# A change to a kernel

A Trainium2 kernel in raw Bass. Each change is traced through the code before it is run; then its result is given, and at the end why.

## The inputs

From the reference program:

~~~python
D_MODEL = 2048
BATCH = 1
SEQ = 256
DEPTH = 1
DEC_BATCH = 8
DEC_SEQ = 1
PAST_LEN = 2048
PAGE_SIZE = 128
D_MIX = D_MODEL
W_LRU = D_MIX // 2
W_SSD = D_MIX - W_LRU
LRU_HEADS = 16
LRU_BLOCK = W_LRU // LRU_HEADS
LRU_C = 8.0
SSD_HEAD_DIM = 64
SSD_HEADS = W_SSD // SSD_HEAD_DIM
SSD_GROUPS = 2
SSD_HPG = SSD_HEADS // SSD_GROUPS
SSD_STATE = 128
SSD_CHUNK = 128
CONV_W = 4
SSD_CONV_DIM = W_SSD + 2 * SSD_GROUPS * SSD_STATE
IN_COLS = 2 * W_LRU + W_SSD + SSD_CONV_DIM + SSD_HEADS
D_FF = 5632
N_MOD = 9
EPS = 1e-6
kernel_name = "hymba_style_rglru_ssd_macaron_decoder_step"
~~~

The reference program's inputs, by name, type and shape:

~~~text
x_prompt: float32 [1, 256, 2048]
x_sample: float32 [8, 1, 2048]
c_prompt: float32 [1, 2048]
c_sample: float32 [8, 2048]
state_lru_h: float32 [1, 8, 1024]
state_lru_conv: float32 [1, 8, 3, 1024]
state_ssm: float32 [1, 8, 16, 64, 128]
state_ssd_conv: float32 [1, 8, 3, 1536]
w_ada: float32 [1, 2048, 18432]
b_ada: float32 [1, 18432]
g_ffn1: float32 [1, 2048]
w_up1: float32 [1, 2048, 11264]
w_down1: float32 [1, 5632, 2048]
g_mix: float32 [1, 2048]
w_in: float32 [1, 2048, 4624]
lru_conv_w: float32 [1, 4, 1024]
lru_conv_b: float32 [1, 1024]
lru_wa: float32 [1, 16, 64, 64]
lru_ba: float32 [1, 1024]
lru_wi: float32 [1, 16, 64, 64]
lru_bi: float32 [1, 1024]
lru_lambda: float32 [1, 1024]
ssd_conv_w: float32 [1, 4, 1536]
ssd_conv_b: float32 [1, 1536]
ssd_dt_bias: float32 [1, 16]
ssd_A_log: float32 [1, 16]
ssd_D: float32 [1, 16]
ssd_norm_g: float32 [1, 1024]
w_out: float32 [1, 2048, 2048]
g_ffn2: float32 [1, 2048]
w_up2: float32 [1, 2048, 11264]
w_down2: float32 [1, 5632, 2048]
w_ada_f: float32 [2048, 4096]
b_ada_f: float32 [4096]
g_final: float32 [2048]
~~~

## The kernel

This version passes the check below. Parts that the changes do not touch are left out, as marked.

~~~python
from contextlib import ExitStack
import concourse.bass as bass
from concourse import mybir
F32 = mybir.dt.float32
F32R = mybir.dt.float32r
ALU = mybir.AluOpType
ACT = mybir.ActivationFunctionType
AX_X = mybir.AxisListType.X
P = 128
D = 2048
KD = D // P
NT = 256
NB = 8
COLS = NT + NB
FF = 5632
KF = FF // P
NCHUNK = 2
KC = KF // NCHUNK
UPS = KC // 2
QS = KD // 4
UNITS = QS * UPS
DNS = KD // 2
W = 1024
KW = W // P
# ... lines 25 to 28 left out
KX = CONV_C // P
IN_COLS = 2 * W + W + CONV_C + NHEAD
EPS = 1e-6
PAIR = 256
# ... lines 33 to 36 left out
SH1, SC1, G1, SH2, SC2, G2, SH3, SC3, G3, SHF, SCF = range(11)
S_FF1 = 0
S_XBC = S_FF1 + NCHUNK * (UPS + DNS)
# ... lines 40 to 44 left out
S_END = S_FF2 + NCHUNK * (UPS + DNS)
# ... lines 46 to 89 left out
        self.eng, self.sem, self.n = eng, sem, 0
# ... lines 91 to 96 left out
    def link(self, ins):
        self.add(ins)
        self.wait()
def build(nc, ins, outs):
    with ExitStack() as ctx:
        def sb(name, shape, dt=F32):
            return ctx.enter_context(nc.sbuf_tensor(name, shape, dt))
        def sem(name):
            return ctx.enter_context(nc.semaphore(name))
# ... lines 106 to 112 left out
        mods = sb("mods", [P, 11, KD, 9])
        gain = sb("gain", [P, KD, 9])
        ident = sb("ident", [P, P])
        tri = sb("tri", [P, P])
        ones = sb("ones", [P, P])
        cT = sb("cT", [P, KD, 32])
        eps = sb("eps", [P, 1])
        rstd = sb("rstd", [P, COLS])
        sumsq = sb("sumsq", [P, 2, COLS])
        part = sb("part", [P, 2, COLS])
        part2 = sb("part2", [P, 2, COLS])
        samp = sb("samp", [P, KD, NB])
        silu_g = sb("silu_g", [P, 2, COLS])
        ntile = sb("ntile", [P, 4, NT])
# ... lines 127 to 132 left out
        def layout(entries):
            at, made = base, []
            for name, shape, dt in entries:
                made.append(nc.alloc_sbuf_tensor_at(name, shape, dt, offset=at))
                size = 4
                for n in shape[1:]:
                    size *= n
                at += -(-size // 32) * 32
            assert at <= base + room, (entries[0][0], at - base, room)
            return made
        ada, act_hi, act_lo = layout([
            ("ada", [P, 4, D], F32), ("act_hi", [P, KC, COLS], F32R), ("act_lo", [P, KC, COLS], F32R)])
        ada_sum = outcol[:, 0:512]
        _, first, rowbuf = layout([
            ("ada_s", [P, 4, D], F32), ("first", [P, 4, D], F32), ("rowbuf", [P, E_TILES, P], F32)])
        xrows = raw[:, 2:4, :]
        latebuf = mods[:, 5:11, :, :].rearrange("p a k r -> p (a k r)")[
# ... lines 150 to 157 stand in the diff
            ("xbc", [P, KX, COLS], F32),
            ("out_l", [P, KW, COLS], F32),
            ("cin", [P, 2, 2, CPAD], F32), ("cfull", [P, 2, COUT], F32),
            ("cval", [P, 2, COLS], F32),
            ("xdt", [P, W], F32), ("xdec", [P, W], F32), ("btok", [P, 2, P], F32),
# ... lines 163 to 171 left out
            ("dts_f", [P, KW, NB], F32), ("dcs_f", [P, KW, NB], F32), ("xsdt", [P, KW, NB], F32),
# ... lines 173 to 182 left out
        main = ctx.enter_context(nc.psum_tensor("main", [P, 4, 512], F32))
        b4, b5, b6, b7 = (ctx.enter_context(nc.psum_tensor(f"b{n}", [P, 512], F32))
# ... lines 185 to 191 left out
        drained = [sem("drained_even"), sem("drained_odd")]
        ada_used, ada_copied = sem("ada_used"), sem("ada_copied")
        ada_turned, mod_ready = sem("ada_turned"), sem("mod_ready")
# ... lines 195 to 200 left out
        sumsq_ready, sumsq_spread, std_ready = sem("sumsq_ready"), sem("sumsq_spread"), sem("std_ready")
        aff_ready, hhi_ready, h_ready = sem("aff_ready"), sem("hhi_ready"), sem("h_ready")
# ... lines 203 to 215 left out
            sem(n) for n in ("gate_made", "gate_taken", "decay_tanh", "decay_ready", "sqrt_ready",
                             "hl_ready", "out_l_ready", "ix_ready"))
        col_spread, spread_done = sem("col_spread"), sem("spread_done")
        st_in = [sem(f"st_in{i}") for i in range(4)]
        st_out = [sem(f"st_out{i}") for i in range(4)]
# ... lines 221 to 228 stand in the diff
        w_in = ins["w_in"][0].rearrange("(k p) n -> p k n", p=P)
        w_out = ins["w_out"][0].rearrange("(k p) n -> p k n", p=P)
        w_ada = ins["w_ada"][0].rearrange("(k p) n -> p k n", p=P)
        w_ada_f = ins["w_ada_f"].rearrange("(k p) n -> p k n", p=P)
        ssm_in = ins["state_ssm"][0].rearrange("b (t q) p n -> t (q p) b n", q=2)
# ... lines 234 to 241 left out
        g_of = {n: smallcol(n, KD) for n in ("g_ffn1", "g_mix", "g_ffn2", "g_final")}
        plan = []
        def ffn_plan(f, s, e, o):
            for c in range(NCHUNK):
                if (f, c) == (0, 0):
                    s, e, o = s + UPS, e + UNITS, o + UNITS
                else:
                    plan.append(("up", s, UPS, 1, e, o, (f, c)))
                    s, e, o = s + UPS, e + UPS, o + UPS
                plan.append(("down", s, DNS // 2, 2, e, o, (f, c)))
                s, e, o = s + DNS, e + DNS // 2, o + DNS // 2
            return s, e, o
        s, e, o = ffn_plan(0, 0, 0, 0)
        assert s == S_XBC
        plan.append(("xbc", S_XBC, 1, 1, e, o, 0))
        plan.append(("dt", S_DT, 1, 1, e + 1, o + 1, None))
        e, o = e + 2, o + 1
        for what, n, at in (("xbc", KX // 4 - 1, S_DT + 1), ("lru", S_Z - S_LRU, S_LRU),
                            ("z", S_OUT - S_Z, S_Z), ("out", S_FF2 - S_OUT, S_OUT)):
            for t in range(n):
                plan.append((what, at + t, 1, 1, e, o, t + (what == "xbc")))
# ... lines 263 to 268 stand in the diff
            for n, count in enumerate(counts):
                per_step[at + n] = count
        step_of = [0] * 8 + [n // 4 for n in range(40)]
        products_at, vec_ends = {}, {}
        for s in sorted(per_step):
# ... lines 274 to 291 left out
            stream_landed.append(slot_landed[n % 4])
        E_DT = [g[4] for g in plan if g[0] == "dt"][0]
        XBC_AT = [(g[1], g[4], g[5]) for g in plan if g[0] == "xbc"]
        Z_AT = [(g[1], g[4], g[5]) for g in plan if g[0] == "z"]
        XL_AT = [(g[1], g[4]) for g in plan if g[0] == "lru"]
# ... lines 297 to 304 stand in the diff
            for i in range(seg[2]):
                yield i, i == seg[2] - 1
        def at_step(seg, i, k):
            kind, s0_, _, per, e0, o0, _ = seg
            s = i * per + (s0_ + k)
            if kind == "down":
                return s, i * (per // 2) + (e0 + (k + 1) // 2), i * (per // 2) + (o0 + k // 2), k % 2
            return s, i * per + (e0 + k), i * per + (o0 + k), 0
        def last_kind(n):
            return PIECE_KIND[plan[n + 1][0]] if n + 1 < len(plan) else None
        def differs(n):
            return last_kind(n) != PIECE_KIND[plan[n][0]]
        def unit_source(seg, i, k, j):
            kind, _, _, per, _, _, what = seg
# ... lines 319 to 347 left out
        def windows(r):
            return cin[:, r, :, SAMP0:SAMP0 + NB * CW].rearrange("p j (b w) -> p j b w", w=CW)
# ... lines 350 to 353 left out
        def cin_filled(idx):
            _, par, before = pair_of_conv(idx)
            return drained[par], before + 1
        def conv_params(idx, j):
            if idx < 6:
                t = 2 * idx + j
                return (lambda w: smallcol("ssd_conv_w", 1, w * KX + t)), smallcol("ssd_conv_b", 1, t)
            t = 2 * (idx - 6) + j
            return (lambda w: smallcol("lru_conv_w", 1, w * KW + t)), smallcol("lru_conv_b", 1, t)
        def row_copies(eng, copies, landed):
# ... lines 364 to 369 stand in the diff
        FIRST_PIECES = {0: (0,), 3: (1, 2, 3)}
        LATE_COPIES = [c for c in ROW_COPIES if c[2] >= E_TILES]
        def unit_pieces(u):
            for v in (2 * u + 3, 2 * u + 4):
                if v > 3:
                    yield (v // 8, v % 8, "full") if v < 2 * UNITS else (UPS, v - 2 * UNITS, "down")
        block = ctx.enter_context(nc.Block())
        @block.sync
        def _(sp):
            def ada_load(a):
                vec, k = divmod(a, KD)
                sp.wait_ge(ada_used, a - 3)
                if vec >= SHF:
                    src = w_ada_f[:, k, (vec - SHF) * D:(vec - SHF + 1) * D]
                else:
                    src = w_ada[:, k, vec * D:(vec + 1) * D]
                sp.dma_start(ada[:, k % 4, :], src).then_inc(ada_landed[k % 4], 16)
            row_copies(sp, [c for c in ROW_COPIES if c[2] < C_TILES], c_rows)
            for i in range(8):
                for v in range(2):
                    sp.dma_start(quarter_slot(i)[:, v], quarter_columns(0, i, v)).then_inc(
                        (ada_landed, first_landed)[i // 4][i % 4], 16)
            for u in range(UNITS):
                if u == 2:
                    sp.wait_ge(rows_turned, 2 + KD // 2)
                n = u - 4
                if 0 <= n < 40:
                    sp.wait_ge(ada_used, n + (5 if n >= 4 else 1))
                    q, i = stream(n)
                    if q is None:
                        sp.dma_start(ada[:, n % 4, :], w_ada[:, i, G1 * D:(G1 + 1) * D]).then_inc(ada_landed[n % 4], 16)
                    else:
                        for v in range(2):
                            sp.dma_start(quarter_slot(n % 4)[:, v], quarter_columns(q, i, v)).then_inc(ada_landed[n % 4], 16)
                if u >= 4:
                    sp.wait_ge(lo_done, 2 * u - 6)
                for g, src in enumerate(quarter_unit(u)):
                    dst = raw[:, u % 4, g * PIECE:(g + 1) * PIECE].rearrange("p (k n) -> p k n", k=4)
                    sp.dma_start(dst, src).then_inc((w_landed, u_landed)[g][u % 4], 16)
# ... lines 409 to 411 left out
            for n, seg in enumerate(plan):
                kind, s_first, _, per, _, _, what = seg
                for i, _ in turns(seg):
                    for k in range(per):
                        s = at_step(seg, i, k)[0]
                        for j in range(4):
                            sp.wait_ge(lo_done, s * 8 + (2 * j - 6))
# ... lines 419 to 421 left out
                            sp.dma_start(dst, unit_source(seg, i, k, j)).then_inc(w_landed[j], 16)
                            if j == 2:
                                for a in loads_at.get(s, ()):
                                    if a == G3 * KD:
                                        sp.wait_ge(h_ready, 3 * KD)
# ... lines 427 to 437 stand in the diff
                sp.wait_ge(st_out[i], 16 * 4)
            sp.wait_ge(stored, 16 * (len(OUT_COPIES) + 1 + 5))
        @block.gpsimd
        def _(pool):
            ch = Chain(pool, pool_chain)
            ch.link(pool.memset(ident[:, :], 0.0))
            ch.link(pool.affine_select(out=ident[:, :], in_=ident[:, :], compare_op=ALU.not_equal,
                                       fill=1.0, base=0, pattern=[[-1, P]], channel_multiplier=1))
            ch.link(pool.memset(ones[:, :], 1.0))
            pool.memset(eps[:, :], EPS)
            pool.memset(cT[:, :, :], 0.0)
            pool.affine_select(out=tri[:, :], in_=ones[:, :], compare_op=ALU.is_ge, fill=0.0,
                               base=0, pattern=[[1, P]], channel_multiplier=-1).then_inc(consts_ready, 1)
            pool.wait_ge(piece_used, 8 * S_XBC)
# ... lines 452 to 455 left out
            def history(idx):
                name, t, kk = ("state_ssd_conv", 2 * idx, KX) if idx < 6 else \
# ... lines 458 to 465 left out
            def capture(idx):
                kk, t, a, b = (KX, 2 * idx, "ssd_conv_prompt", "ssd_conv_sample") if idx < 6 else \
# ... lines 468 to 514 left out
        def _(act):
            ch = Chain(act, act_chain)
            A = nc.scalar.activation
            def hi_piece(s, m, kind):
# ... lines 519 to 522 left out
                A(split_view(w_hi, m, kind), raw_piece(m, kind), ACT.Copy).then_inc(hi_done, 1)
# ... lines 524 to 531 left out
            def ada_copy(vec):
                act.wait_ge(ada_used, vec * KD + KD)
                A(ada_sum[:, :], (b7 if vec == G1 else b4)[:, :], ACT.Copy).then_inc(ada_copied, 1)
            def quarter_copy(q):
                act.wait_ge(ada_used, 8 + UPS * q if q == 0 else 8 + UPS * (q - 1) + 8)
                A(ada_sum[:, 0:PAIR], b4[:, 0:PAIR], ACT.Copy).then_inc(ada_copied, 1)
            def quarter_hi(q, inserts):
                ks = slice(4 * q, 4 * q + 4)
                act.wait_ge(aff_ready, 5 * q + 1)
                A(h_hi[:, ks, NT:COLS], samp[:, ks, :], ACT.Copy).then_inc(hhi_ready, 1)
                for kk in range(4):
                    act.wait_ge(aff_ready, 5 * q + 2 + kk)
                    A(h_hi[:, 4 * q + kk, 0:NT], ntile[:, kk, :], ACT.Identity,
                      bias=mods[:, SH1, 4 * q + kk, 0:1]).then_inc(hhi_ready, 1)
                    for m in inserts.get(kk, ()):
                        hi_piece(0, m, "full")
            def norm_std(n, width):
                act.wait_ge(sumsq_spread, n)
                A(rstd[:, :], b6[:, 0:COLS], ACT.Sqrt, bias=eps[:, 0:1], scale=1.0 / width).then_inc(std_ready, 1)
            def norm_hi(shift, a0, s, inserts):
                act.wait_ge(aff_ready, a0 + 1)
                A(h_hi[:, :, NT:COLS], samp[:, :, :], ACT.Copy).then_inc(hhi_ready, 1)
                for k in range(KD):
                    act.wait_ge(aff_ready, a0 + 2 + k)
                    A(h_hi[:, k, 0:NT], ntile[:, k % 4, :], ACT.Identity,
                      bias=mods[:, shift, k, 0:1]).then_inc(hhi_ready, 1)
# ... lines 558 to 565 left out
            for b in range(KD // 2):
# ... lines 567 to 570 left out
                A((part, part2)[b % 2][:, :, :], x[:, 2 * b:2 * b + 2, :], ACT.Square).then_inc(square_made, 1)
# ... lines 572 to 574 left out
            def conv_first(idx):
# ... lines 576 to 589 left out
                for j in range(2):
                    w, b = conv_params(idx, j)
                    A(cfull[:, j, :], cin[:, r, j, 0:COUT], ACT.Identity, bias=b,
                      scale=w(0)).then_inc(conv0_ready, 1)
# ... lines 594 to 601 left out
            def gate_tanh(t):
# ... lines 603 to 605 left out
                for gt, bank in ((0, b4), (1, b7)):
                    A(th[:, gt, t % 2, :], bank[:, 0:COLS], ACT.Tanh, bias=half_b[:, gt, t:t + 1],
                      scale=0.5).then_inc(gate_taken, 1)
# ... lines 609 to 623 left out
            def act_tasks(kind, t, j):
# ... lines 625 to 635 left out
                if kind == "xbc":
# ... lines 637 to 648 left out
                    if u == 9:
# ... lines 650 to 652 left out
                        A(sp4[0:NB, 0:NHEAD], dA[0:NB, 2, :], ACT.Exp).then_inc(decl_ready, 1)
                if kind in ("lru", "z"):
# ... lines 655 to 661 left out
                    if r == 2:
                        for g in range(2):
                            act.wait_ge(st_made, 1)
                            A(s0t[:, g * 512:(g + 1) * 512], (b5, b6)[g][:, :], ACT.Copy).then_inc(st_placed, 1)
                    if r == 3:
                        act.wait_ge(st_made, 2)
                        for g in range(2):
                            A(s0[:, 4 * g:4 * g + 4, :], (b5, b6)[g][:, :].rearrange("p (t n) -> p t n", n=P),
                              ACT.Copy).then_inc(st_placed, 1)
# ... lines 671 to 674 left out
                if kind == "lru":
# ... lines 676 to 679 left out
                    if j == 3:
# ... lines 681 to 683 left out
                        for h in range(2):
                            by = lam2[:, 1, 2 * t + h:2 * t + h + 1]
                            A(aa[:, h, :], th[:, 0, h, :], ACT.Exp, bias=by, scale=by).then_inc(decay_ready, 1)
                        for h in range(2):
                            by = lam2[:, 0, 2 * t + h:2 * t + h + 1]
                            act.wait_ge(decay_ready, 2 * t + h + 1)
                            A(th[:, 0, h, :], th[:, 0, h, :], ACT.Tanh, bias=by, scale=by).then_inc(decay_tanh, 1)
                        act.wait_ge(decay_tanh, 2 * (t + 1))
                        A(th[:, 0, :, :], th[:, 0, :, :], ACT.Sqrt, scale=0.25).then_inc(sqrt_ready, 1)
                if (kind == "lru" and j == 0 and t) or (kind == "z" and u == 0):
# ... lines 694 to 697 left out
                    A(gel[:, :, :], main[:, 2:4, 0:COLS], ACT.Gelu_apprx_tanh).then_inc(drained[1], 1)
                if kind == "lru" and j < 2:
                    spread_copy(2 * t + j, (spread_b, spread_c)[j][:, :, :])
                if kind == "z" and u == 7:
                    act.wait_ge(piece_used, 8 * S_OUT - 2)
                    for k in range(4):
                        A(h_hi[:, k, :], out_l[:, k, :], ACT.Copy).then_inc(hhi_ready, 1)
                if kind == "z" and u in Z_SLOTS:
# ... lines 706 to 711 left out
                    A(silu_g[:, :, :], main[:, 2 * par:2 * par + 2, 0:COLS], ACT.Tanh, scale=0.5).then_inc(z_tanh, 1)
                if kind == "z" and u == 7:
                    norm_std(3, W)
                    for k in range(4, KW):
                        A(h_hi[:, k, :], out_l[:, k, :], ACT.Copy).then_inc(hhi_ready, 1)
                    act.wait_ge(piece_used, 8 * S_OUT)
                    for k in range(KW):
                        act.wait_ge(aff_ready, N2 + k + 1)
                        A(h_hi[:, KW + k, :], xbc[:, k, :], ACT.Copy).then_inc(hhi_ready, 1)
                if kind == "out":
                    if u == 2:
                        act.wait_ge(out_turned, 2)
                        A(outrow[:, 0:4, :], b5[:, :].rearrange("p (a n) -> p a n", n=P), ACT.Copy)
                        A(outrow[:, 4, :], b6[:, 0:P], ACT.Copy).then_inc(out_rows_ready, 1)
# ... lines 726 to 737 left out
            for u in range(UNITS):
# ... lines 739 to 746 left out
                if q == 0:
                    act.wait_ge(piece_used, 2 * u + 1)
                    A(acc_g[:, two, :], main[:, 0:2, 0:COLS], ACT.Copy).then_inc(drained[0], 1)
                    act.wait_ge(piece_used, 2 * u + 2)
                    A(acc_u[:, two, :], main[:, 2:4, 0:COLS], ACT.Copy).then_inc(drained[1], 1)
# ... lines 752 to 759 left out
                if q == QS - 1:
                    act.wait_ge(drained[0], u + 1)
                    act.wait_ge(act_ready, pair)
                    A(silu_g[:, :, :], acc_g[:, two, :], ACT.Silu).then_inc(silu_made, 1)
            for n, seg in enumerate(plan):
                kind, s_first, count, per, _, _, what = seg
                nxt = last_kind(n)
                for i, last in turns(seg):
                    for k in range(per):
                        s, e_, o_, par = at_step(seg, i, k)
                        follows = nxt if last and k == per - 1 else PIECE_KIND[kind]
                        for j in range(4):
                            pieces_ahead(s, j, PIECE_KIND[kind], follows)
                            if kind == "up" and j == 1:
                                act.wait_ge(piece_used, s * 8 + 4)
                                act.wait_ge(drained[1], o_)
                                A(silu_g[:, :, :], main[:, 0:2, 0:COLS], ACT.Silu).then_inc(drained[0], 1)
                            if j == 1 and s in vec_ends:
# ... lines 778 to 802 stand in the diff
            TT, TS, STT = dve.tensor_tensor, dve.tensor_scalar, dve.scalar_tensor_tensor
            def lo_piece(s, m, kind):
                v = s * 8 + m
                dve.wait_ge(hi_done, v + 1)
                TT(split_view(w_lo, m, kind), raw_piece(m, kind),
                   split_view(w_hi, m, kind).bitcast(F32), ALU.subtract).then_inc(lo_done, 1)
            def pieces_ahead(s, j, kind, nxt):
                for m in (2 * j + 3, 2 * j + 4):
                    if m == 3 and s in NORM_STEPS:
                        continue
                    if m == 10 and s + 1 in NORM_STEPS:
                        continue
                    if m < 8:
                        lo_piece(s, m, kind)
                    elif nxt is not None:
                        lo_piece(s + 1, m - 8, nxt)
            def mod_place(vec):
                dve.wait_ge(ada_turned, vec + 3)
                src = (b7 if vec == G1 else b4)[:, :].rearrange("p (q j r) -> p q j r", q=4, j=4)[:, :, :, 0:9]
                dst = mods[:, vec:vec + 1, :, :].rearrange("p a (j q) r -> p (a q) j r", q=4)
                bias = smallcol("b_ada", KD, vec * KD).rearrange(
# ... lines 824 to 826 left out
                ins_.then_inc(mod_ready, 1)
            def quarter_place(q):
                dve.wait_ge(ada_turned, q + 1)
                src = b4[:, 0:PAIR].rearrange("p (c v h r) -> p c v h r", c=2, v=2, h=2)
                for v in range(2):
                    for c in range(2):
                        k = slice(4 * q + c, 4 * q + c + 3, 2)
                        bias = smallcol("b_ada", KD, v * KD)[:, k].unsqueeze(2).to_broadcast([P, 2, 9])
                        ins_ = TT(mods[:, v, k, :], src[:, c, v, :, 0:9], bias, ALU.add)
                ins_.then_inc(mod_ready, 1)
            def quarter_gain(q):
                ks = slice(4 * q, 4 * q + 4)
                dve.wait_ge(mod_ready, q + 1)
# ... lines 840 to 844 left out
                TT(samp[:, ks, :], samp[:, ks, :], mods[:, SH1, ks, 1:9], ALU.add).then_inc(aff_ready, 1)
            def quarter_aff(q):
                if q:
                    dve.wait_ge(h_ready, 4 * q)
                for kk in range(4):
                    k = 4 * q + kk
                    STT(ntile[:, kk, :], x[:, k, 0:NT], gain[:, k, 0:1], rstd[:, 0:NT],
                        ALU.mult, ALU.mult).then_inc(aff_ready, 1)
            def quarter_lo(q, inserts):
                ks = slice(4 * q, 4 * q + 4)
                dve.wait_ge(hhi_ready, 5 * q + 1)
                TT(h_lo[:, ks, NT:COLS], samp[:, ks, :], h_hi[:, ks, NT:COLS].bitcast(F32), ALU.subtract)
                for kk in range(4):
                    k = 4 * q + kk
                    dve.wait_ge(hhi_ready, 5 * q + 2 + kk)
# ... lines 860 to 863 left out
            def make_gain(vec, name):
                dve.wait_ge(mod_ready, vec + 3)
                ch.link(STT(gain[:, :, :], mods[:, vec, :, :], 1.0,
                            g_of[name].unsqueeze(2).to_broadcast([P, KD, 9]), ALU.add, ALU.mult))
            def make_gate(vec, factor):
                dve.wait_ge(mod_ready, vec + 3)
                ch.link(TS(mods[:, vec, :, :], mods[:, vec, :, :], factor, None, ALU.mult))
            def norm_samples():
                ch.link(TT(samp[:, :, :], x[:, :, NT:COLS],
                           rstd[:, NT:COLS].unsqueeze(1).to_broadcast([P, KD, NB]), ALU.mult))
                ch.link(TT(samp[:, :, :], samp[:, :, :], gain[:, :, 1:9], ALU.mult))
            def norm(n, shift, a0, h0, s, inserts):
                dve.wait_ge(std_ready, n)
                ch.link(dve.reciprocal(rstd[:, :], rstd[:, :]))
                norm_samples()
                TT(samp[:, :, :], samp[:, :, :], mods[:, shift, :, 1:9], ALU.add).then_inc(aff_ready, 1)
                def lo(k):
                    dve.wait_ge(hhi_ready, a0 + 2 + k)
                    STT(h_lo[:, k, 0:NT], ntile[:, k % 4, :], mods[:, shift, k, 0:1],
                        h_hi[:, k, 0:NT].bitcast(F32), ALU.add, ALU.subtract).then_inc(h_ready, 1)
                for k in range(KD):
                    if k >= 4:
                        dve.wait_ge(h_ready, h0 + k - 3)
                    STT(ntile[:, k % 4, :], x[:, k, 0:NT], gain[:, k, 0:1], rstd[:, 0:NT],
                        ALU.mult, ALU.mult).then_inc(aff_ready, 1)
                    if k == 1:
                        dve.wait_ge(hhi_ready, a0 + 1)
                        TT(h_lo[:, :, NT:COLS], samp[:, :, :], h_hi[:, :, NT:COLS].bitcast(F32), ALU.subtract)
                    if k >= 1:
                        lo(k - 1)
                    if k in inserts:
                        lo_piece(s, inserts[k], "full")
                lo(KD - 1)
            def add_branch(vec, s, par, before, n0, squares):
                dve.wait_ge(piece_used, s)
                ps = main[:, 2 * par:2 * par + 2, :]
                for h in range(2):
                    xt = x[:, n0 + h:n0 + h + 1, 0:NT]
                    STT(xt, ps[:, h:h + 1, 0:NT], mods[:, vec, n0 + h:n0 + h + 1, 0:1].rearrange("p a b -> p (a b)"),
                        xt, ALU.mult, ALU.add)
                xs = x[:, n0:n0 + 2, :]
                TT(part[:, :, NT:COLS], ps[:, :, NT:COLS], mods[:, vec, n0:n0 + 2, 1:9],
                   ALU.mult).then_inc(drained[par], 1)
                dve.wait_ge(drained[par], before + 1)
                ch.link(TT(xs[:, :, NT:COLS], xs[:, :, NT:COLS], part[:, :, NT:COLS], ALU.add))
# ... lines 909 to 914 stand in the diff
                if b == 0:
                    ins_ = dve.tensor_copy(small[:, 0:C_TILES * P], bank[:, 0:C_TILES * P])
                elif b == 1:
                    ins_ = dve.tensor_copy(small[:, C_TILES * P:E_TILES * P], bank[:, 0:(E_TILES - C_TILES) * P])
                elif b < 2 + KD // 2:
# ... lines 920 to 927 left out
            def add_square(b):
                dve.wait_ge(square_made, b + 1)
                ins_ = TT(sumsq[:, :, :], sumsq[:, :, :], (part, part2)[b % 2][:, :, :], ALU.add)
                ins_.then_inc(sumsq_ready if b == KD // 2 - 1 else square_added, 1)
# ... lines 932 to 944 left out
            dve.wait_ge(std_ready, 1)
# ... lines 946 to 957 left out
            def conv_tile(idx, j, marks, w):
                tap, _ = conv_params(idx, j)
# ... lines 960 to 964 left out
            def conv_last(idx, j, marks):
                tap, _ = conv_params(idx, j)
# ... lines 967 to 990 left out
            def prep(c):
# ... lines 992 to 1001 left out
                TT(xdec[:, :].rearrange("p (h n) -> p h n", n=64), xdt[:, :].rearrange("p (h n) -> p h n", n=64),
                   decl[:, c, :].unsqueeze(2).to_broadcast([P, NHEAD, 64]), ALU.mult).then_inc(prep_done, 1)
# ... lines 1004 to 1010 left out
            def item_m(k):
# ... lines 1012 to 1017 left out
                TT(dmat[:, k % 2, :, :], dmat[:, k % 2, :, :],
                   cbm[:, g, :].unsqueeze(1).to_broadcast([P, 2, P]), ALU.mult).then_inc(m_ready, 1)
            def item_y(k):
# ... lines 1021 to 1023 left out
                STT(v, v, dfeat[:, t:t + 1], b6[:, 0:P], ALU.mult, ALU.add).then_inc(y_placed, 1)
            def sum_item(n):
# ... lines 1026 to 1028 left out
                dve.tensor_reduce(samp[:, 4 * g + i, 4 * half:4 * half + 4], prod[n % 2], AX_X, ALU.add).then_inc(st_sum, 1)
            def dve_tasks(kind, t, j, s, o_, e_):
# ... lines 1031 to 1033 left out
                if kind == "xbc":
                    if j in (1, 3) and u != 3:
                        conv_taps(2 * t + j // 2)
                    if u == 4:
# ... lines 1038 to 1044 left out
                        STT(sp2[:, :], spt[:, :], -1.0, spt[:, :], ALU.mult, ALU.max).then_inc(abs_ready, 1)
# ... lines 1046 to 1113 left out
                if (kind == "lru" and t) or kind == "z":
# ... lines 1115 to 1127 left out
                    if j == 1 and (kind == "lru" or t == 0):
                        dve.wait_ge(hl_ready, q + 1)
                        dve.wait_ge(drained[1], DRAIN_GL + q + 1)
# ... lines 1131 to 1133 left out
                if kind == "lru" and j == 3:
                    dve.wait_ge(gate_taken, 4 * (t + 1))
                    STT(th[:, 1, :, :], th[:, 1, :, :], 1.0, cval[:, :, :], ALU.add, ALU.mult).then_inc(ix_ready, 1)
                def out_l_lo(k):
                    dve.wait_ge(hhi_ready, N2 + k + 1)
# ... lines 1139 to 1142 left out
                if kind == "z" and u in Z_SLOTS:
                    p_ = Z_SLOTS.index(u)
                    par = p_ % 2
                    if p_ == 0:
                        dve.wait_ge(sumsq_spread, 2)
                        ch.link(dve.memset(sumsq[:, :, :], 0.0))
                    dve.wait_ge(z_tanh, p_ + 1)
                    STT(silu_g[:, :, :], silu_g[:, :, :], 1.0, main[:, 2 * par:2 * par + 2, 0:COLS],
                        ALU.add, ALU.mult).then_inc(drained[par], 1)
                    dve.wait_ge(drained[par], Z_AT[p_ // 2][1 + par] + 1)
# ... lines 1153 to 1155 left out
                    STT(v, v, 0.5, silu_g[:, :, 0:NT], ALU.mult, ALU.mult).then_inc(sz_ready, 1)
# ... lines 1157 to 1159 left out
                if kind == "z" and u == 7:
# ... lines 1161 to 1166 left out
                    dve.tensor_reduce(sumsq[:, 0, NT:COLS], samp[:, 0:KW, :].rearrange("p t b -> p b t"),
                                      AX_X, ALU.add).then_inc(sumsq_ready, 1)
                    dve.wait_ge(std_ready, 3)
# ... lines 1170 to 1173 left out
                    for k in range(KW + 1):
                        if k < KW:
                            STT(xbc[:, k, :], xbc[:, k, :], smallcol("ssd_norm_g", 1, k), rstd[:, :],
                                ALU.mult, ALU.mult).then_inc(aff_ready, 1)
                        if k:
                            dve.wait_ge(hhi_ready, N2 + KW + k)
                            TT(h_lo[:, KW + k - 1, :], xbc[:, k - 1, :], h_hi[:, KW + k - 1, :].bitcast(F32),
                               ALU.subtract).then_inc(h_ready, 1)
                    dve.wait_ge(mod_ready, G2 + 3)
# ... lines 1183 to 1186 left out
                if kind == "out" and u == 15:
                    dve.memset(part2[:, 0, 0:1], 0.0).then_inc(sumsq_ready, 1)
# ... lines 1189 to 1192 left out
            for u in range(UNITS):
# ... lines 1194 to 1197 left out
                if q:
                    dve.wait_ge(piece_used, 2 * u + 1)
                    TT(acc_g[:, two, :], acc_g[:, two, :], main[:, 0:2, 0:COLS], ALU.add).then_inc(drained[0], 1)
# ... lines 1201 to 1210 left out
                if q:
                    dve.wait_ge(piece_used, 2 * u + 2)
                    TT(acc_u[:, two, :], acc_u[:, two, :], main[:, 2:4, 0:COLS], ALU.add).then_inc(drained[1], 1)
                if q == QS - 1:
                    dve.wait_ge(drained[1], u + 1)
                    dve.wait_ge(silu_made, pair + 1)
                    ch.link(TT(part[:, :, :], silu_g[:, :, :], acc_u[:, two, :], ALU.mult))
                    ch.link(TS(act_hi[:, two, :], part[:, :, :], 1.0, None, ALU.mult))
                    TT(act_lo[:, two, :], part[:, :, :], act_hi[:, two, :].bitcast(F32),
                       ALU.subtract).then_inc(act_ready, 1)
            for n, seg in enumerate(plan):
                kind, s_first, count, per, _, _, what = seg
                nxt = last_kind(n)
                squares = kind == "down" and what[1] == NCHUNK - 1
                if kind == "down" and what[1] == 0:
# ... lines 1226 to 1231 stand in the diff
                    for i in range(4):
                        dve.wait_ge(st_out[i], 16 * 4)
                    dve.wait_ge(stored, 16 * (len(OUT_COPIES) + 1))
                for i, last in turns(seg):
                    for k in range(per):
                        s, e_, o_, par = at_step(seg, i, k)
                        follows = nxt if last and k == per - 1 else PIECE_KIND[kind]
                        for j in range(4):
# ... lines 1240 to 1242 left out
                            if kind == "up" and j == 3:
                                f, c = what
                                pair, done = i, i + NCHUNK * UPS * f + UPS * c
                                dve.wait_ge(piece_used, s * 8 + 8)
                                dve.wait_ge(drained[0], e_ + 1)
                                dve.wait_ge(act_ready, done)
                                TT(part[:, :, :], silu_g[:, :, :], main[:, 2:4, 0:COLS],
                                   ALU.mult).then_inc(drained[1], 1)
                                dve.wait_ge(drained[1], o_ + 1)
                                hi = act_hi[:, 2 * pair:2 * pair + 2, :]
                                ch.link(TS(hi, part[:, :, :], 1.0, None, ALU.mult))
                                TT(act_lo[:, 2 * pair:2 * pair + 2, :], part[:, :, :], hi.bitcast(F32),
                                   ALU.subtract).then_inc(act_ready, 1)
                            if kind == "down" and j == 3:
                                n0 = 2 * (i * per + k)
# ... lines 1258 to 1288 stand in the diff
            def turn(out, src):
                return nc.tensor.transpose(out, src, ident[:, :])
            def turn_part(out, src, rows=P):
                return MM(out, src, ident[0:rows, 0:rows], start=True, stop=True)
            def ada_product(a):
                vec, k = divmod(a, KD)
                pe.wait_ge(ada_landed[k % 4], slot_landed[k % 4] + 16 * ((vec - 3) * 4 + k // 4 + 1))
                if k == 0:
                    pe.wait_ge(mod_ready, vec + 2)
                for j in range(4):
                    last = MM(b4[32 * j:32 * j + 32, :], cT[:, k, :], ada[:, k % 4, j * 512:(j + 1) * 512],
                              start=k == 0, stop=k == KD - 1, tile_position=(0, 32 * j))
                last.then_inc(ada_used, 1)
            def quarter_product(q, i, slot):
                if i == 0:
                    pe.wait_ge(*((mod_ready, q) if q else (c_ready, 1)))
# ... lines 1305 to 1320 left out
            def ada_turn(vec):
                pe.wait_ge(ada_copied, vec + 3)
# ... lines 1323 to 1330 left out
            def sumsq_total(n):
                pe.wait_ge(sumsq_ready, n)
                MM(b6[:, 0:COLS], ones[:, :], sumsq[:, 0, :], start=True, stop=False)
                MM(b6[:, 0:COLS], ones[:, :], sumsq[:, 1, :], start=False, stop=True).then_inc(sumsq_spread, 1)
            def piece(s, m, kind, par, h_base=None, act_base=None, before=None, in_act=False):
                pe.wait_ge(lo_done, s * 8 + (m + 1))
                if before:
                    pe.wait_ge(drained[par], before)
# ... lines 1339 to 1342 left out
                for kk in range(PIECES[kind][m]):
# ... lines 1344 to 1349 left out
                    for half in range(wide // P):
                        cols = slice(kk * wide + half * P, kk * wide + half * P + P)
# ... lines 1352 to 1357 left out
            def rows_batch(b):
# ... lines 1359 to 1377 left out
                else:
                    pe.wait_ge(late_rows, LATE_ROWS)
                    pe.wait_ge(std_ready, 1)
# ... lines 1381 to 1400 left out
            def unit_piece(u, g):
# ... lines 1402 to 1404 left out
                if u:
                    pe.wait_ge(drained[g], u)
                for kk in range(4):
# ... lines 1408 to 1410 left out
                    for half in range(2):
                        cols = slice(kk * PAIR + half * P, kk * PAIR + half * P + P)
# ... lines 1413 to 1487 left out
            def gates(t):
# ... lines 1489 to 1499 left out
                MM(b7[:, 0:COLS], gates_w[:, 1, t, :], cval[:, t % 2, :], start=True, stop=True).then_inc(gate_made, 1)
            def pe_tasks(kind, t, j, e_):
                u = 4 * t + j
                if kind == "xbc":
                    if u == 4:
                        pe.wait_ge(drained[0], E_DT + 1)
                        pe.wait_ge(std_ready, 2)
                        turn(b6[:, 0:P], dtq[:, 0:P])
                        turn(b6[:, P:2 * P], dtq[:, P:2 * P])
                        turn_part(b6[0:NB, 2 * P:3 * P], dtq[:, 2 * P:2 * P + NB]).then_inc(dt_turned, 1)
                    if u == 7:
# ... lines 1511 to 1513 left out
                        MM(b7[:, 32:64], ones[:, :], both, start=True, stop=True).then_inc(cs_spread, 1)
                    if u == 10:
                        pe.wait_ge(dexp_ready, 1)
                        MM(b6[:, 0:2 * P].rearrange("p (a n) -> p a n", a=2), ones[0:NB, :],
                           sumsq[0:NB, :, 0:P], start=True, stop=True).then_inc(samp_spread, 1)
# ... lines 1519 to 1543 left out
                if kind == "out" and u == 1:
                    pe.wait_ge(captured, 10)
                    pe.wait_ge(h_captured, 4)
                    for tile in range(OUT_TILES):
                        bank = (b5, b6)[tile // 4]
                        if tile == 4:
                            pe.wait_ge(std_ready, 3)
# ... lines 1551 to 1568 left out
            for n, seg in enumerate(plan):
                kind, s_first, count, per, _, _, what = seg
# ... lines 1571 to 1580 left out
                for i, last in turns(seg):
                    for k in range(per):
                        s, e_, o_, par = at_step(seg, i, k)
                        for j in range(4):
# ... lines 1585 to 1587 left out
                            for m in (2 * j, 2 * j + 1):
                                if kind == "out" and what == 0 and m == 1:
                                    pe.wait_ge(y_placed, 16)
                                    sumsq_total(3)
                                if pk == "full":
                                    par_m, first = m // 4, m % 4 == 0
                                else:
                                    par_m, first = par, m == 0
                                piece(s, m, pk, par_m, h_base if m < 4 else None,
                                      act_base, (e_, o_)[par_m] if first else None, kind == "down")
                            if j == 2 and s in vec_ends:
# ... lines 1599 to 1615 stand in the diff
        "lru_conv_b", "lru_wa", "lru_ba", "lru_wi", "lru_bi", "lru_lambda", "ssd_conv_w", "ssd_conv_b",
        "ssd_dt_bias", "ssd_A_log", "ssd_D", "ssd_norm_g", "w_out", "g_ffn2", "w_up2", "w_down2",
        "w_ada_f", "b_ada_f", "g_final"]
_OUTS = [("y_prompt", (1, NT, D)), ("y_sample", (NB, 1, D)), ("lru_h_prompt", (1, 1, W)),
         ("lru_conv_prompt", (1, 1, CW - 1, W)), ("ssm_prompt", (1, 1, NHEAD, 64, NSTATE)),
         ("ssd_conv_prompt", (1, 1, CW - 1, CONV_C)), ("lru_h_sample", (1, NB, W)),
         ("lru_conv_sample", (1, NB, CW - 1, W)), ("ssm_sample", (1, NB, NHEAD, 64, NSTATE)),
         ("ssd_conv_sample", (1, NB, CW - 1, CONV_C))]
# ... lines 1624 to 1639 left out
~~~

## The check

Each version is built for the chip and then run in the instruction-level simulator with its race detector on. The run must end, and the outputs must be finite and agree with the reference within bounds. A version can fail by a data race, a semaphore race, a deadlock, NaN or inf, wrong values, a read of memory that it has not written, or a refusal by the build. The simulator fills memory that was never written with NaN and refuses most reads of bytes that still belong to an earlier tile. The race detector takes semaphore waits and drains, with what follows from them, as order. Queue order serves between TensorE's matmuls and transposes, except in the row-tile case below; on another engine it does not order a compute instruction's write after an earlier compute instruction's read, whatever the distance. It also counts as data races, when nothing orders them, two engines on one PSUM bank and 32-partition quadrant, reads included; two matmuls from different row tiles of one tiling mode into one bank and quadrant; and two Pool instructions in which different Q7 cores both read or both write the same 16 partitions, the cores being counted from each operand's start partition. A wait on an engine's compute instruction covers its earlier compute instructions. Most reads of SBUF or PSUM bytes last written under another tensor's name are refused, padding included.

## Change 1, to the kernel above

~~~diff
--- before.py
+++ after.py
@@ -150,8 +150,8 @@
             :, 0:(ROW_TILES - E_TILES) * P].rearrange("p (t n) -> p t n", n=P)
         _, acc_g, acc_u = layout([
             ("ada_a", [P, 4, D], F32), ("acc_g", [P, KC, COLS], F32), ("acc_u", [P, KC, COLS], F32)])
-        _, yrows, ysrow = layout([
-            ("ada_e", [P, 4, D], F32), ("yrows", [P, 2, D], F32), ("ysrow", [P, P], F32)])
+        shift_row, yrows, ysrow = layout([
+            ("shift_row", [P, D], F32), ("yrows", [P, 2, D], F32), ("ysrow", [P, P], F32)])
         (xbc, out_l, cin, cfull, cval, xdt, xdec, btok, cbm, s0, s0t, state, spread_b, spread_c,
          gates_w, th, rec, dA, spt, sp2, sp3, sp4, lam2, half_b, exp_a, cst, decl, tot, cdf, dfeat,
          dts_f, dcs_f, xsdt, zs) = layout([
@@ -221,8 +221,8 @@
         st_new, st_prod, st_sum = sem("st_new"), sem("st_prod"), sem("st_sum")
         z_tanh, sz_ready = sem("z_tanh"), sem("sz_ready")
         out_turned, out_rows_ready, stored = sem("out_turned"), sem("out_rows_ready"), sem("stored")
-        y_turned = sem("y_turned")
-        y_rows_even, y_rows_odd = sem("y_rows_even"), sem("y_rows_odd")
+        y_turned, y_ready, ys_made, ys_ready = sem("y_turned"), sem("y_ready"), sem("ys_made"), sem("ys_ready")
+        scaled, shift_made, shift_copied = sem("scaled"), sem("shift_made"), sem("shift_copied")
         h_captured, xdt_ready = sem("h_captured"), sem("xdt_ready")
         w_up = [ins[n][0].rearrange("(k p) n -> p k n", p=P) for n in ("w_up1", "w_up2")]
         w_down = [ins[n][0].rearrange("(k p) n -> p k n", p=P) for n in ("w_down1", "w_down2")]
@@ -263,6 +263,7 @@
                 e, o = e + 1, o + 1
         s, e, o = ffn_plan(1, S_FF2, e, o)
         assert s == S_END
+        LAST_E, LAST_O = e, o
         per_step = {}
         for at, counts in ((UPS, (3, 3, 3, 3, 2, 2, 2, 2)), (UPS + DNS, (4,) * UPS), (2 * UPS + DNS, (2,) * DNS),
                            (S_FF2, (2,) * 8), (S_FF2 + UPS, (2,) * DNS), (S_FF2 + UPS + DNS, (2,) * 8)):
@@ -297,8 +298,8 @@
         DRAIN_GL = [g[5] for g in plan if g[0] == "lru"][0]
         N1 = QS * 5
         N2 = N1 + KD + 1
-        AFF_FINAL = N2 + KW + (KD + 1) + 1
-        HHI_FINAL = N2 + 2 * KW + (KD + 1)
+        S_LAST = S_END - DNS
+        GROUPS = [(g, c) for g in range(4) for c in range(2)]
         PIECE_KIND = {"up": "full", "down": "down", "dt": "dt", "xbc": "full", "lru": "full",
                       "z": "full", "out": "full"}
         def turns(seg):
@@ -364,6 +365,8 @@
             for name, r, tile, at, m in copies:
                 dst = rowbuf[at:at + m, tile, :] if tile < E_TILES else latebuf[at:at + m, tile - E_TILES, :]
                 eng.dma_start(dst, rows_of(name)[r:r + m, :]).then_inc(landed, 16)
+        def y_bank(n):
+            return b4[:, :] if n % 5 == 2 else main[:, (0, 1, None, 2, 3)[n % 5], :]
         def item_place(n):
             q, i = n // 4, n % 4
             return 4 * (q // 2) + i, slice(4 * (q % 2), 4 * (q % 2) + 4)
@@ -427,11 +430,10 @@
                                         sp.wait_ge(stored, 16 * (len(OUT_COPIES) + 1))
                                     ada_load(a)
             for q in range(4):
-                sp.wait_ge(y_rows_even, q + 1)
-                sp.wait_ge(y_rows_odd, q + 1)
+                sp.wait_ge(y_ready, 2 * q + 2)
                 sp.dma_start(outs["y_prompt"][0].rearrange("(c p) n -> p c n", p=P)[:, :, q * 512:(q + 1) * 512],
                              yrows[:, :, q * 512:(q + 1) * 512]).then_inc(stored, 16)
-            sp.wait_ge(y_rows_even, 5)
+            sp.wait_ge(ys_ready, 1)
             sp.dma_start(outs["y_sample"].rearrange("b s (t p) -> (b s t) p", p=P),
                          ysrow[:, :]).then_inc(stored, 16)
             for i in range(4):
@@ -778,25 +780,18 @@
                                 ada_copy(vec_ends[s])
                             if kind not in ("up", "down"):
                                 act_tasks(kind, what or 0, j)
+                            if j == 3 and S_LAST <= s < S_LAST + 4:
+                                g = s - S_LAST
+                                act.wait_ge(shift_made, g + 1)
+                                A(shift_row[:, g * 512:(g + 1) * 512], b5[:, :], ACT.Copy).then_inc(shift_copied, 1)
                 if kind == "down" and what[0] == 0 and what[1] == 1 and plan[n + 1][0] == "xbc":
                     hi_piece(S_XBC, 3, "full")
                     norm_std(2, D)
                     norm_hi(SH2, N1, S_XBC, {})
-            norm_std(5, D)
-            for q in range(KW + 2):
-                for k in (2 * q, 2 * q + 1):
-                    if k < KD:
-                        act.wait_ge(aff_ready, AFF_FINAL + k + 1)
-                        A(ntile[:, k % 4, :], ntile[:, k % 4, :], ACT.Identity,
-                          bias=mods[:, SHF, k, 0:1]).then_inc(hhi_ready, 1)
-                q -= 2
-                if q < 0 or q % 2:
-                    continue
-                act.wait_ge(y_turned, q + 1)
-                A(yrows[:, :, q * PAIR:(q + 1) * PAIR],
-                  main[:, q % 4, :].rearrange("p (c n) -> p c n", c=2), ACT.Copy).then_inc(y_rows_even, 1)
-            act.wait_ge(y_turned, KW + 1)
-            A(ysrow[:, :], b7[:, 0:P], ACT.Copy).then_inc(y_rows_even, 1)
+            act.wait_ge(sumsq_spread, 5)
+            A(rstd[:, 0:2 + NB], b6[:, 0:2 + NB], ACT.Sqrt, bias=eps[:, 0:1], scale=1.0 / D).then_inc(std_ready, 1)
+            act.wait_ge(y_turned, len(GROUPS) + 1)
+            A(ysrow[:, :], b7[:, 0:P], ACT.Copy).then_inc(ys_ready, 1)
         @block.vector
         def _(dve):
             ch = Chain(dve, dve_chain)
@@ -909,6 +904,13 @@
                 if squares:
                     ch.link(TT(part2[:, :, :], xs, xs, ALU.mult))
                     ch.link(TT(sumsq[:, :, :], sumsq[:, :, :], part2[:, :, :], ALU.add))
+                if vec == G3 and squares:
+                    if n0 == KD - 2:
+                        dve.memset(part2[:, 0, 0:1], 0.0).then_inc(sumsq_ready, 1)
+                    for h in range(2):
+                        v = x[:, n0 + h, 0:NT]
+                        last = TS(v, v, gain[:, n0 + h, 0:1], None, ALU.mult)
+                    last.then_inc(scaled, 1)
             def place(b):
                 bank = (b5, b6)[b % 2]
                 dve.wait_ge(rows_turned, b + 1)
@@ -1226,6 +1228,8 @@
                     make_gate(G1 if what[0] == 0 else G3, 0.5)
                 if squares and (n == 0 or plan[n - 1][0] == "up"):
                     ch.link(dve.memset(sumsq[:, :, :], 0.0))
+                    if what[0] == 1:
+                        make_gain(SCF, "g_final")
                 if kind == "down":
                     dve.wait_ge(act_ready, NCHUNK * UPS * what[0] + UPS * (what[1] + 1))
                 if kind == "up" and what == (1, 0):
@@ -1258,31 +1262,26 @@
                                 add_branch((G1, G3)[what[0]], s * 8 + 8, par, (e_, o_)[par], n0, squares)
                             if kind not in ("up", "down"):
                                 dve_tasks(kind, what or 0, j, s, o_, e_)
-                if kind == "down" and squares and (n + 1 == len(plan) or plan[n + 1][0] != "down"):
+                if kind == "down" and squares and what[0] == 0:
                     dve.memset(part2[:, 0, 0:1], 0.0).then_inc(sumsq_ready, 1)
-                    if what[0] == 0:
-                        lo_piece(S_XBC, 2, "full")
-                        lo_piece(S_XBC, 3, "full")
-                        make_gain(SC2, "g_mix")
-                        norm(2, SH2, N1, KD, S_XBC, {})
-            make_gain(SCF, "g_final")
+                    lo_piece(S_XBC, 2, "full")
+                    lo_piece(S_XBC, 3, "full")
+                    make_gain(SC2, "g_mix")
+                    norm(2, SH2, N1, KD, S_XBC, {})
+            ch.link(TT(samp[:, :, :], x[:, :, NT:COLS], gain[:, :, 1:9], ALU.mult))
             dve.wait_ge(std_ready, 5)
-            ch.link(dve.reciprocal(rstd[:, :], rstd[:, :]))
-            norm_samples()
-            ysamp = part[:, 0, 0:P].rearrange("p (b k) -> p k b", k=KD)
-            TT(ysamp, samp[:, :, :], mods[:, SHF, :, 1:9], ALU.add).then_inc(aff_ready, 1)
-            def y_odd(q):
-                dve.wait_ge(y_turned, q + 1)
-                dve.tensor_copy(yrows[:, :, q * PAIR:(q + 1) * PAIR],
-                                main[:, q % 4, :].rearrange("p (c n) -> p c n", c=2)).then_inc(y_rows_odd, 1)
-            for k in range(KD):
-                if k >= 4:
-                    dve.wait_ge(y_turned, (k - 4) // 2 + 1)
-                STT(ntile[:, k % 4, :], x[:, k, 0:NT], gain[:, k, 0:1], rstd[:, 0:NT],
-                    ALU.mult, ALU.mult).then_inc(aff_ready, 1)
-                if k % 4 == 2 and k >= 6:
-                    y_odd(k // 2 - 2)
-            y_odd(7)
+            ch.link(dve.reciprocal(rstd[:, 0:2 + NB], rstd[:, 0:2 + NB]))
+            dve.wait_ge(shift_copied, 4)
+            for n, (g, c) in enumerate(GROUPS):
+                dve.wait_ge(y_turned, n + 1)
+                cols = slice(g * 512, (g + 1) * 512)
+                STT(yrows[:, c, cols], y_bank(n), rstd[:, c:c + 1], shift_row[:, cols],
+                    ALU.mult, ALU.add).then_inc(y_ready, 1)
+                if n == 1:
+                    ch.link(TT(samp[:, :, :], samp[:, :, :],
+                               rstd[:, 2:2 + NB].unsqueeze(1).to_broadcast([P, KD, NB]), ALU.mult))
+                    ysamp = part[:, 0, 0:P].rearrange("p (b k) -> p k b", k=KD)
+                    TT(ysamp, samp[:, :, :], mods[:, SHF, :, 1:9], ALU.add).then_inc(ys_made, 1)
         @block.tensor
         def _(pe):
             MM = nc.tensor.matmul
@@ -1599,17 +1598,43 @@
                                 ada_turn(vec_ends[s])
                             if kind not in ("up", "down"):
                                 pe_tasks(kind, what or 0, j, e_)
-                if kind == "down" and what[1] == NCHUNK - 1 and (n + 1 == len(plan) or plan[n + 1][0] != "down"):
-                    sumsq_total(2 if what[0] == 0 else 5)
-            for q in range(KW):
-                pe.wait_ge(hhi_ready, HHI_FINAL + 2 * q + 2)
-                if q >= 4:
-                    pe.wait_ge((y_rows_even, y_rows_odd)[q % 2], (q - 4) // 2 + 1)
-                for kk in range(2):
-                    for c in range(2):
-                        last = turn(main[:, q % 4, c * NT + kk * P:c * NT + (kk + 1) * P],
-                                    ntile[:, (2 * q + kk) % 4, c * P:(c + 1) * P])
+                            if j == 2 and S_LAST <= s < S_LAST + 4:
+                                g = s - S_LAST
+                                pe.wait_ge(mod_ready, SHF + 3)
+                                if g:
+                                    pe.wait_ge(shift_copied, g)
+                                for q in range(4):
+                                    last_mm = MM(b5[:, q * P:(q + 1) * P], mods[:, SHF, 4 * g + q, 0:1].to_broadcast([P, P]),
+                                                 ident[:, :], start=True, stop=True)
+                                last_mm.then_inc(shift_made, 1)
+                if kind == "down" and what == (0, NCHUNK - 1):
+                    sumsq_total(2)
+            def y_group(n):
+                g, c = GROUPS[n]
+                pe.wait_ge(scaled, 2 * g + 2)
+                if n in (0, 1):
+                    pe.wait_ge(drained[0], LAST_E)
+                if n == 2:
+                    pe.wait_ge(mod_ready, SCF + 3)
+                if n in (3, 4):
+                    pe.wait_ge(drained[1], LAST_O)
+                if n >= 5:
+                    pe.wait_ge(y_ready, n - 4)
+                for i in range(4):
+                    last = turn(y_bank(n)[:, i * P:(i + 1) * P], x[:, 4 * g + i, c * P:(c + 1) * P])
                 last.then_inc(y_turned, 1)
+            for n in range(3):
+                y_group(n)
+            pe.wait_ge(sumsq_ready, 5)
+            for c in range(2):
+                for h in range(2):
+                    MM(b6[:, c:c + 1], sumsq[:, h, c * P:(c + 1) * P], ones[:, 0:1], start=h == 0, stop=h == 1)
+            for h in range(2):
+                last = MM(b6[:, 2:2 + NB], ones[:, :], sumsq[:, h, NT:COLS], start=h == 0, stop=h == 1)
+            last.then_inc(sumsq_spread, 1)
+            for n in range(3, len(GROUPS)):
+                y_group(n)
+            pe.wait_ge(ys_made, 1)
             turn(b7[:, 0:P], part[:, 0, 0:P]).then_inc(y_turned, 1)
 _INS = ["x_prompt", "x_sample", "c_prompt", "c_sample", "state_lru_h", "state_lru_conv", "state_ssm",
         "state_ssd_conv", "w_ada", "b_ada", "g_ffn1", "w_up1", "w_down1", "g_mix", "w_in", "lru_conv_w",
~~~

### Trace

1. Hunks in order.
 - Layout: `ada_e` [P,4,D] is replaced by `shift_row` [P,D], which moves `yrows` and `ysrow` down.
 - Semaphores: `y_rows_even`/`y_rows_odd` go; `y_ready`, `ys_made`, `ys_ready`, `scaled`, `shift_made`, `shift_copied` come.
 - Plan: `LAST_E, LAST_O`, `S_LAST`, `GROUPS`; `AFF_FINAL`, `HHI_FINAL` go. `y_bank` maps groups to main 0, 1, b4, main 2, 3.
 - SP: waits on `y_ready` and `ys_ready`.
 - ACT: copies b5 to `shift_row`; short final Sqrt; `ysrow` copy.
 - DVE `add_branch`: fifth `sumsq_ready`, and x scaled by gain in place. `make_gain(SCF)` moves to the last down segment. New final loop.
 - PE: shift matmuls into b5, `y_group`, new sums in b6.

2. Layout bytes. `shift_row` takes base+0 to 8 KiB, `yrows` 8 to 24 KiB, `ysrow` 24 to 24.5 KiB. All lies inside the 32 KiB of `ada`. Is `ada` still live? DNS = 8 and UPS = 11. The last products are scheduled by `(S_FF2 + UPS + DNS, (2,) * 8)`: 16 products, after two earlier sets of 16 for G3 and SHF. They end at S_FF2+26, while S_LAST = S_FF2+UPS+DNS+UPS = S_FF2+30. PE's product reads therefore precede its `shift_made` in program order, and ACT waits `shift_made` before writing `shift_row`. DVE waits `y_turned` before `yrows`; ACT waits `y_turned` 9 before `ysrow`. Ordered.

3. Are older tenants of base a hazard (`xbc`, `out_l`, `cin` and so on)? SP waits `h_ready, 3 * KD` and `stored` before the first G3 load into `ada`, and DVE waits all `st_out` and `stored` at the up (1,0) segment. The landing waits on PE carry this on to ACT. Under-another-name reads: `shift_row` is written in four 512-column copies before DVE's `wait_ge(shift_copied, 4)`; each `yrows` quarter gets c = 0 and 1 before SP's `y_ready` 2q+2; `ysrow` is written whole. Closed.

4. Shift matmul values. `MM(b5[:, q*P..], mods[:, SHF, 4g+q, 0:1].to_broadcast([P, P]), ident)` gives out[m,n] = sum over k of mods[k]·ident[k,n] = mods[n], on every partition. Column g*512+q*128+n is feature (4g+q)*128+n, matching the (k p) layout. Operands are fp32 SBUF, N = 128, one bank. Four starts in one bank clear bits, but each product is a complete group, so nothing accumulates later. `mod_ready` reaches vec+3 at each `mod_place`; SHF+3 = 12 covers the source.

5. b5 reuse. At g = 0 there is no explicit b5 wait. Its last printed reader is ACT's `outrow` copy in out u = 2. PE's later pieces wait `lo_done`, DVE waits `hi_done`, and ACT issued those much later, so the read is covered. For g = 1..3 PE waits `shift_copied, g`. Deadlock: PE at step S_LAST+g, j = 2 needs only the copy from the previous step; ACT's copy at j = 3 follows PE's j = 2 of the same step. For g = 0 no copy is needed. ACT's look-ahead pieces may wait for PE pieces of the same step, but PE is not held by this step's copy. No cycle.

6. make_gain(SCF) timing. Its `mod_ready, SCF + 3` = 13 is placed by DVE itself when the SCF vector ends, before the last up segment finishes; the call is at the down segment after it. Old gain readers in norm 4 are covered: STT increments `aff_ready`, ACT waits for it, and DVE waits ACT's `hhi_ready`. The write is linked, so the later TS reads are safe.

7. `add_branch`. Order on DVE: STT into x, TT of samples (linked), squares (linked), sumsq (linked), then TS in place. Is the TS a write after an unfinished read? The link on the square covers it, and the sumsq uses unscaled x. Only columns 0:NT are scaled; samples stay raw. At n0 = 14 the part2 memset follows the linked read of part2. `sumsq_ready` had 4 at out u = 15; this is the only fifth, since the old end block is now limited to `what[0] == 0`. Steps run n0 = 0, 2, ..., 14, so `scaled` goes 1..8.

8. Group loop. n=0: (0,0), scaled 2 → x tiles 0..3; waits drained[0] ≥ LAST_E. The last down segment adds 4 to each of e and o, and par alternates, so LAST_E is the full total, reached at DVE's last even read of main 0:2. n=2: (1,0), scaled 4, b4, after mod_ready 13, the last b4 read. n=3, 4: main 2, 3 after drained[1] ≥ LAST_O. n=5: main 0 after y_ready 1 (group 0 consumed). n=6: main 1 after 2. n=7: b4 after 3. Every reuse is five groups back, and n−4 is exactly that group's count. No bank is written while DVE reads it.

9. Sums in b6. `MM(b6[:, c:c+1], sumsq[:, h, c*P..], ones[:, 0:1])` puts token sums on partitions; the sample group gives columns 2..9 on all partitions. Each group finishes its h = 0, 1 pair before the next start, so cleared bits lose nothing; the Trainium skill's PSUM page warns only about groups open at once. ACT reads just columns 0..9, all written, after `sumsq_spread` 5; count four came from earlier norms. Old b6 readers precede through `hi_done`.

10. Final DVE. Does `std_ready` 5 depend on DVE's own loop? PE runs groups 0..2, then sums, before any `y_ready` wait (first at n=5). DVE then consumes group 0 and releases it. No deadlock. `STT(yrows, y_bank, rstd[:, c:c+1], shift_row)` has one PSUM tensor input and an SBUF one, tokens on partitions: x·gain·rstd+shift, right. The y scalar read follows the linked reciprocal.

11. Samples: `samp` = x·gain (linked), times rstd columns 2..9 (linked), plus shift into part[:, 0, 0:P], all 128 columns. Part's former reader was linked in `add_branch`. `samp`'s old ACT reader in norm 4 was answered by `hhi_ready`. `ys_made` then gates PE's transpose into b7, the ninth `y_turned`, and ACT waits 9. Stored: 4+1 = 5 additions, equal to SP's final wait.

12. Names: PE uses `last_mm` within the segment loop, so the loop's `last` survives for DVE-like uses. Removed `hhi_ready`/`aff_ready` increments had waiters only in the removed blocks as printed. Semaphores grow by four; the earlier total is in part left out.

13. Weighing. No fault was found. The riskiest access is ACT's early write of `shift_row` over `ada` slot 0 while the stream still runs; it closes on `act.wait_ge(shift_made, g + 1)` with all 48 final ada products scheduled before S_LAST. Remaining doubt is builder acceptance of the zero-step stationary operand. The forecast is a pass.

Verdict before the run: it passes the check (chance of passing: 86 in 100).

### Result

The version passed the check. It also gave the right result on a Trainium2 chip.

## Why change 1 passed

A near version deadlocked:

~~~text
DeadlockException: Deadlock detected!
simulate(): machine quiescent with 18 timeline(s) still parked — deadlock:
  core 0 I-1198: parked on SemWait { wait: SyncWait { sync_type: semaphore, id: 117, ant_name: Some("lo_done"), wait_mode: sem_ge_imm, wait_value: Some(670), wait_reg: None }, receive_overhead_ns: 0 }
  core 0 I-25011: parked on SemWait { wait: SyncWait { sync_type: semaphore, id: 117, ant_name: Some("lo_done"), wait_mode: sem_ge_imm, wait_value: Some(713), wait_reg: None }, receive_overhead_ns: 12 }
[cut]
~~~

From that version to this one:

~~~diff
--- before.py
+++ after.py
@@ -1604,6 +1604,6 @@
                                 if g:
                                     pe.wait_ge(shift_copied, g)
-                                for i in range(4):
-                                    last_mm = MM(b5[:, i * P:(i + 1) * P], mods[:, SHF, 4 * g + i, 0:1].to_broadcast([P, P]),
+                                for q in range(4):
+                                    last_mm = MM(b5[:, q * P:(q + 1) * P], mods[:, SHF, 4 * g + q, 0:1].to_broadcast([P, P]),
                                                  ident[:, :], start=True, stop=True)
                                 last_mm.then_inc(shift_made, 1)
~~~

The easiest place to break is the new PE block, because it sits inside `for i, last in turns(seg): for k in range(per):`. The next trip calls `at_step(seg, i, k)`, and a down segment has `per` = 2, so `i` must survive from k = 0 to k = 1. The version shown runs its inner loop as `for q in range(4)`, which leaves `i` alone.

The near version used `for i in range(4)`. After step S_LAST, `i` was 3, so k = 1 gave s = 3·2 + S_LAST + 1 = S_LAST + 7 instead of S_LAST + 1. PE's next `pe.wait_ge(lo_done, s * 8 + (m + 1))` then asked for a far later piece. The message's 713 is 8·89 + 1, the first piece of step 89. That fits S_LAST = 82, though the constants between are left out. I-25011 is likely that PE wait.

PE never adds the skipped step's counts to `piece_used`, so the making of later pieces stalls and `lo_done` stops below 670. DVE's own `piece_used` wait for that step, in `add_branch` at j = 3, would come only after piece 670, so DVE is more likely held at `hi_done`; the waits in ACT's `hi_piece` are in lines left out. The 670 wait fits SP's `s * 8 + (2 * j - 6)` at s = 84, j = 2. The deciding rule is Python name scope in the code that emits instructions, together with the monotone semaphore counts; it comes from the code.

On the remaining risks, bank reuse in `y_group` is held by `y_ready`, `drained` and `mod_ready`.

The trace in hindsight. The forecast was right. Steps 5, 8 and 10 carried it: the b5 handshake, main and b4 reuse, and the order in which PE forms the sums before its first `y_ready` wait.

Recomputed numbers agree: 8, 16 and 0.5 KiB, steps S_FF2+26 and S_FF2+30, `mod_ready` 12 and 13, four more semaphores net. 

The trace has a gap: step 12 checked that `last_mm` spares `last` but never tested the inner index against `i`, the near version's fault. Steps 5 and 12 rest partly on left-out lines, for earlier b5 users and the semaphore total. The result settles the doubt over the zero-step stationary operand, in the build and on the chip.

To carry over. When a block with its own loop is inserted into the body of a Python loop that emits instructions, check every name it binds against the enclosing loops' variables, and work out the step index of the very next trip.
